# Seeding the expert loop's handshake semaphores from the accumulator memsets, with every dependent wait shifted by one

A Trainium2 kernel in raw Bass, reviewed for correctness before it was run.

## The reference

~~~python
import jax, jax.numpy as jnp
from jax import lax
import numpy as np
D_MODEL = 1024
BATCH = 1
SEQ = 256
DEPTH = 1
DEC_BATCH = 8
DEC_SEQ = 4
PAST_LEN = 2048
PAGE_SIZE = 128
MIX_WIDTH = D_MODEL
GDN_HEADS = 4
GDN_DK = 128
GDN_DV = MIX_WIDTH // 2 // GDN_HEADS
GLA_HEADS = 4
GLA_DK = 64
GLA_DV = (MIX_WIDTH - GDN_HEADS * GDN_DV) // GLA_HEADS
GLA_GATE_RANK = 16
GLA_GATE_NORMALIZER = 16.0
CONV_WIDTH = 4
CHUNK = 64
N_EXPERTS = 32
TOP_K = 4
D_FF = D_MODEL
SWIGLU_LIMIT = 7.0
SWIGLU_ALPHA = 1.702
MOE_BLOCK = 128
RMS_EPS = 1e-6
L2_EPS = 1e-6
GDN_QK_W = GDN_HEADS * GDN_DK
GDN_V_W = GDN_HEADS * GDN_DV
GDN_CONV_CH = 2 * GDN_QK_W + GDN_V_W
GLA_QK_W = GLA_HEADS * GLA_DK
GLA_V_W = GLA_HEADS * GLA_DV
IN_SPLITS = (GDN_CONV_CH, GDN_V_W, GDN_HEADS, GDN_HEADS, GLA_QK_W, GLA_QK_W, GLA_V_W, GLA_V_W, GLA_GATE_RANK)
IN_DIM = sum(IN_SPLITS)
kernel_name = "hymba_gdn_gla_moe_step"
def rmsnorm(x, w):
    xf = x.astype(jnp.float32)
    y = xf * lax.rsqrt(jnp.mean(xf * xf, axis=-1, keepdims=True) + RMS_EPS)
    return (y * w.astype(jnp.float32)).astype(x.dtype)
def gated_rmsnorm(o, w, z):
    of = o.astype(jnp.float32)
    y = of * lax.rsqrt(jnp.mean(of * of, axis=-1, keepdims=True) + RMS_EPS)
    return y * w.astype(jnp.float32) * jax.nn.silu(z.astype(jnp.float32))
def l2norm(x):
    return x * lax.rsqrt(jnp.sum(x * x, axis=-1, keepdims=True) + L2_EPS)
def split_cols(t, sizes):
    out, off = [], 0
    for s in sizes:
        out.append(t[..., off:off + s])
        off += s
    return out
def to_heads(t, n_heads):
    b, s, w = t.shape
    return t.reshape(b, s, n_heads, w // n_heads).transpose(0, 2, 1, 3)
def pad_time(t, pad):
    widths = [(0, 0)] * t.ndim
    widths[2] = (0, pad)
    return jnp.pad(t, widths)
def causal_conv(u, buf, w):
    t_len = u.shape[1]
    xc = jnp.concatenate([buf.astype(u.dtype), u], axis=1)
    out = xc[:, 0:t_len] * w[0]
    for i in range(1, CONV_WIDTH):
        out = out + xc[:, i:i + t_len] * w[i]
    return jax.nn.silu(out), xc[:, -(CONV_WIDTH - 1):]
def gated_delta_rule(q, k, v, g, beta, s0):
    b, h, t_len, dk = q.shape
    dv = v.shape[-1]
    c = min(CHUNK, t_len)
    pad = (-t_len) % c
    if pad:
        q, k, v, g, beta = (pad_time(a, pad) for a in (q, k, v, g, beta))
    n = (t_len + pad) // c
    q = q.reshape(b, h, n, c, dk)
    k = k.reshape(b, h, n, c, dk)
    v = v.reshape(b, h, n, c, dv)
    g_cum = jnp.cumsum(g.reshape(b, h, n, c), axis=-1)
    beta = beta.reshape(b, h, n, c)
    tril = jnp.tril(jnp.ones((c, c), bool))
    strict = jnp.tril(jnp.ones((c, c), bool), -1)
    decay = jnp.exp(jnp.where(tril, g_cum[..., :, None] - g_cum[..., None, :], -jnp.inf))
    kb = k * beta[..., None]
    vb = v * beta[..., None]
    m = jnp.where(strict, jnp.einsum('bhnid,bhnjd->bhnij', kb, k) * decay, 0.0)
    eye = jnp.eye(c, dtype=m.dtype)
    t_inv = lax.linalg.triangular_solve(eye + m, jnp.broadcast_to(eye, m.shape), left_side=True,
                                        lower=True, unit_diagonal=True)
    u = jnp.einsum('bhnij,bhnjd->bhnid', t_inv, vb)
    w = jnp.einsum('bhnij,bhnjd->bhnid', t_inv, kb * jnp.exp(g_cum)[..., None])
    a_intra = jnp.einsum('bhnid,bhnjd->bhnij', q, k) * decay
    def step(s, inp):
        q_c, k_c, u_c, w_c, gc_c, a_c = inp
        v_new = u_c - jnp.einsum('bhcd,bhde->bhce', w_c, s)
        o = jnp.einsum('bhcd,bhde->bhce', q_c * jnp.exp(gc_c)[..., None], s) + \
            jnp.einsum('bhij,bhje->bhie', a_c, v_new)
        g_last = gc_c[..., -1]
        s = s * jnp.exp(g_last)[..., None, None] + \
            jnp.einsum('bhcd,bhce->bhde', k_c * jnp.exp(g_last[..., None] - gc_c)[..., None], v_new)
        return s, o
    xs = tuple(jnp.moveaxis(a, 2, 0) for a in (q, k, u, w, g_cum, a_intra))
    s_fin, o = lax.scan(step, s0, xs)
    o = jnp.moveaxis(o, 0, 2).reshape(b, h, n * c, dv)[:, :, :t_len]
    return o, s_fin
def gla_chunked(q, k, v, gk, s0):
    b, h, t_len, dk = q.shape
    dv = v.shape[-1]
    c = min(CHUNK, t_len)
    pad = (-t_len) % c
    if pad:
        q, k, v, gk = (pad_time(a, pad) for a in (q, k, v, gk))
    n = (t_len + pad) // c
    q = q.reshape(b, h, n, c, dk)
    k = k.reshape(b, h, n, c, dk)
    v = v.reshape(b, h, n, c, dv)
    b_cum = jnp.cumsum(gk.reshape(b, h, n, c, dk), axis=-2)
    tril = jnp.tril(jnp.ones((c, c), bool))[:, :, None]
    def step(s, inp):
        q_c, k_c, v_c, b_c = inp
        o_inter = jnp.einsum('bhcd,bhde->bhce', q_c * jnp.exp(b_c), s)
        dec = jnp.exp(jnp.where(tril, b_c[:, :, :, None, :] - b_c[:, :, None, :, :], -jnp.inf))
        a = jnp.einsum('bhid,bhjd,bhijd->bhij', q_c, k_c, dec)
        o = o_inter + jnp.einsum('bhij,bhje->bhie', a, v_c)
        b_last = b_c[:, :, -1]
        s = jnp.exp(b_last)[..., None] * s + \
            jnp.einsum('bhcd,bhce->bhde', k_c * jnp.exp(b_last[:, :, None] - b_c), v_c)
        return s, o
    xs = tuple(jnp.moveaxis(a, 2, 0) for a in (q, k, v, b_cum))
    s_fin, o = lax.scan(step, s0, xs)
    o = jnp.moveaxis(o, 0, 2).reshape(b, h, n * c, dv)[:, :, :t_len]
    return o, s_fin
def token_mixers(h, conv_buf, s_gdn, s_gla, w_in, conv_w, gdn_a_log, gdn_dt_bias, gdn_norm_w,
                 gla_gk_w, gla_gk_b, gla_norm_w, w_out):
    f32 = jnp.float32
    b, t_len, _ = h.shape
    proj = h @ w_in
    qkv_raw, gdn_z, gdn_a, gdn_b, gla_q, gla_k, gla_v, gla_g, gla_lr = split_cols(proj, IN_SPLITS)
    qkv, conv_new = causal_conv(qkv_raw, conv_buf, conv_w)
    q, k, v = split_cols(qkv.astype(f32), (GDN_QK_W, GDN_QK_W, GDN_V_W))
    q = l2norm(to_heads(q, GDN_HEADS)) * (GDN_DK ** -0.5)
    k = l2norm(to_heads(k, GDN_HEADS))
    v = to_heads(v, GDN_HEADS)
    beta = jax.nn.sigmoid(gdn_b.astype(f32)).transpose(0, 2, 1)
    g = (-jnp.exp(gdn_a_log.astype(f32)) *
         jax.nn.softplus(gdn_a.astype(f32) + gdn_dt_bias.astype(f32))).transpose(0, 2, 1)
    o_gdn, s_gdn_new = gated_delta_rule(q, k, v, g, beta, s_gdn.astype(f32))
    o_gdn = gated_rmsnorm(o_gdn.transpose(0, 2, 1, 3), gdn_norm_w,
                          gdn_z.reshape(b, t_len, GDN_HEADS, GDN_DV)).reshape(b, t_len, GDN_V_W)
    gk = jax.nn.log_sigmoid((gla_lr @ gla_gk_w + gla_gk_b).astype(f32)) / GLA_GATE_NORMALIZER
    o_gla, s_gla_new = gla_chunked(to_heads(gla_q.astype(f32), GLA_HEADS) * (GLA_DK ** -0.5),
                                   to_heads(gla_k.astype(f32), GLA_HEADS),
                                   to_heads(gla_v.astype(f32), GLA_HEADS),
                                   to_heads(gk, GLA_HEADS), s_gla.astype(f32))
    o_gla = gated_rmsnorm(o_gla.transpose(0, 2, 1, 3), gla_norm_w,
                          gla_g.reshape(b, t_len, GLA_HEADS, GLA_DV)).reshape(b, t_len, GLA_V_W)
    out = jnp.concatenate([o_gdn, o_gla], axis=-1).astype(h.dtype) @ w_out
    return (out, conv_new.astype(conv_buf.dtype), s_gdn_new.astype(s_gdn.dtype),
            s_gla_new.astype(s_gla.dtype))
def moe(x2d, w_router, b_router, w_up, b_up, w_down, b_down):
    f32 = jnp.float32
    n_tok, d = x2d.shape
    logits = x2d.astype(f32) @ w_router.astype(f32) + b_router.astype(f32)
    top_v, top_i = lax.top_k(logits, TOP_K)
    gates = jax.nn.softmax(top_v, axis=-1)
    n_assign = n_tok * TOP_K
    flat_e = top_i.reshape(-1)
    flat_tok = jnp.arange(n_assign, dtype=jnp.int32) // TOP_K
    flat_g = gates.reshape(-1)
    order = jnp.argsort(flat_e)
    se = flat_e[order]
    counts = jnp.bincount(flat_e, length=N_EXPERTS)
    padded = (counts + MOE_BLOCK - 1) // MOE_BLOCK * MOE_BLOCK
    pend = jnp.cumsum(padded)
    pstart = pend - padded
    ustart = jnp.cumsum(counts) - counts
    dest = pstart[se] + (jnp.arange(n_assign, dtype=jnp.int32) - ustart[se])
    n_rows = (n_assign + MOE_BLOCK - 1) // MOE_BLOCK * MOE_BLOCK + N_EXPERTS * MOE_BLOCK
    n_blocks = n_rows // MOE_BLOCK
    row_tok = jnp.full((n_rows,), n_tok, jnp.int32).at[dest].set(flat_tok[order])
    row_gate = jnp.zeros((n_rows,), f32).at[dest].set(flat_g[order])
    block_e = jnp.minimum(jnp.searchsorted(pend, jnp.arange(n_blocks) * MOE_BLOCK, side='right'),
                          N_EXPERTS - 1)
    x_pad = jnp.concatenate([x2d, jnp.zeros((1, d), x2d.dtype)], axis=0)
    xb = x_pad[row_tok].reshape(n_blocks, MOE_BLOCK, d)
    def expert_block(args):
        xe, e = args
        gu = xe @ w_up[e] + b_up[e]
        gate = jnp.minimum(gu[:, :D_FF], SWIGLU_LIMIT)
        up = jnp.clip(gu[:, D_FF:], -SWIGLU_LIMIT, SWIGLU_LIMIT)
        act = (up + 1.0) * gate * jax.nn.sigmoid(SWIGLU_ALPHA * gate)
        return act @ w_down[e] + b_down[e]
    yb = lax.map(expert_block, (xb, block_e)).reshape(n_rows, d)
    out = jnp.zeros((n_tok + 1, d), f32).at[row_tok].add(yb.astype(f32) * row_gate[:, None])
    return out[:n_tok].astype(x2d.dtype)
def trunk(x, conv_st, gdn_st, gla_st, rms_mix_w, w_in, conv_w, gdn_a_log, gdn_dt_bias, gdn_norm_w,
          gla_gk_w, gla_gk_b, gla_norm_w, w_out, rms_ffn_w, w_router, b_router, w_up, b_up,
          w_down, b_down, rms_final_w):
    convs, gdns, glas = [], [], []
    for l in range(DEPTH):
        mix, c_new, g_new, a_new = token_mixers(
            rmsnorm(x, rms_mix_w[l]), conv_st[l], gdn_st[l], gla_st[l], w_in[l], conv_w[l],
            gdn_a_log[l], gdn_dt_bias[l], gdn_norm_w[l], gla_gk_w[l], gla_gk_b[l], gla_norm_w[l], w_out[l])
        x = x + mix
        b, t_len, d = x.shape
        x = x + moe(rmsnorm(x, rms_ffn_w[l]).reshape(b * t_len, d), w_router[l], b_router[l],
                    w_up[l], b_up[l], w_down[l], b_down[l]).reshape(b, t_len, d)
        convs.append(c_new)
        gdns.append(g_new)
        glas.append(a_new)
    return rmsnorm(x, rms_final_w), jnp.stack(convs), jnp.stack(gdns), jnp.stack(glas)
def setup_inputs(seed: int = 0) -> dict:
    key = jax.random.key(seed)
    ks = jax.random.split(key, 24)
    f32 = jnp.float32
    L, D = DEPTH, D_MODEL
    def nrm(k, shape, scale):
        return jax.random.normal(k, shape, f32) * scale
    dt = jnp.exp(jax.random.uniform(ks[9], (L, GDN_HEADS), f32, np.log(1e-3), np.log(1e-1)))
    return {
        "x_prompt": nrm(ks[0], (BATCH, SEQ, D), 1.0),
        "x_sample": nrm(ks[1], (DEC_BATCH, DEC_SEQ, D), 1.0),
        "state_gdn_conv": nrm(ks[2], (L, DEC_BATCH, CONV_WIDTH - 1, GDN_CONV_CH), 1.0),
        "state_gdn": nrm(ks[3], (L, DEC_BATCH, GDN_HEADS, GDN_DK, GDN_DV), 0.1),
        "state_gla": nrm(ks[4], (L, DEC_BATCH, GLA_HEADS, GLA_DK, GLA_DV), 0.1),
        "rms_mix_w": 1.0 + nrm(ks[5], (L, D), 0.02),
        "w_in": nrm(ks[6], (L, D, IN_DIM), D ** -0.5),
        "conv_w": nrm(ks[7], (L, CONV_WIDTH, GDN_CONV_CH), CONV_WIDTH ** -0.5),
        "gdn_a_log": jnp.log(jax.random.uniform(ks[8], (L, GDN_HEADS), f32, 1.0, 16.0)),
        "gdn_dt_bias": dt + jnp.log(-jnp.expm1(-dt)),
        "gdn_norm_w": 1.0 + nrm(ks[10], (L, GDN_DV), 0.02),
        "gla_gk_w": nrm(ks[11], (L, GLA_GATE_RANK, GLA_QK_W), GLA_GATE_RANK ** -0.5),
        "gla_gk_b": nrm(ks[12], (L, GLA_QK_W), 0.01),
        "gla_norm_w": 1.0 + nrm(ks[13], (L, GLA_DV), 0.02),
        "w_out": nrm(ks[14], (L, MIX_WIDTH, D), MIX_WIDTH ** -0.5),
        "rms_ffn_w": 1.0 + nrm(ks[15], (L, D), 0.02),
        "w_router": nrm(ks[16], (L, D, N_EXPERTS), D ** -0.5),
        "b_router": nrm(ks[17], (L, N_EXPERTS), 0.01),
        "w_up": nrm(ks[18], (L, N_EXPERTS, D, 2 * D_FF), D ** -0.5),
        "b_up": nrm(ks[19], (L, N_EXPERTS, 2 * D_FF), 0.01),
        "w_down": nrm(ks[20], (L, N_EXPERTS, D_FF, D), D_FF ** -0.5),
        "b_down": nrm(ks[21], (L, N_EXPERTS, D), 0.01),
        "rms_final_w": 1.0 + nrm(ks[22], (D,), 0.02),
    }
def reference(x_prompt, x_sample, state_gdn_conv, state_gdn, state_gla, rms_mix_w, w_in, conv_w,
              gdn_a_log, gdn_dt_bias, gdn_norm_w, gla_gk_w, gla_gk_b, gla_norm_w, w_out, rms_ffn_w,
              w_router, b_router, w_up, b_up, w_down, b_down, rms_final_w):
    bp = x_prompt.shape[0]
    conv0 = jnp.zeros((DEPTH, bp) + state_gdn_conv.shape[2:], state_gdn_conv.dtype)
    gdn0 = jnp.zeros((DEPTH, bp) + state_gdn.shape[2:], state_gdn.dtype)
    gla0 = jnp.zeros((DEPTH, bp) + state_gla.shape[2:], state_gla.dtype)
    y_prompt, conv_prompt, gdn_prompt, gla_prompt = trunk(
        x_prompt, conv0, gdn0, gla0, rms_mix_w, w_in, conv_w, gdn_a_log, gdn_dt_bias, gdn_norm_w,
        gla_gk_w, gla_gk_b, gla_norm_w, w_out, rms_ffn_w, w_router, b_router, w_up, b_up, w_down,
        b_down, rms_final_w)
    y_sample, conv_sample, gdn_sample, gla_sample = trunk(
        x_sample, state_gdn_conv, state_gdn, state_gla, rms_mix_w, w_in, conv_w, gdn_a_log,
        gdn_dt_bias, gdn_norm_w, gla_gk_w, gla_gk_b, gla_norm_w, w_out, rms_ffn_w, w_router,
        b_router, w_up, b_up, w_down, b_down, rms_final_w)
    return (y_prompt, y_sample, conv_prompt, gdn_prompt, gla_prompt, conv_sample, gdn_sample, gla_sample)
_drawn_inputs = setup_inputs
def setup_inputs(seed=0):
    import zlib
    import numpy as np
    out = dict(_drawn_inputs(seed))
    spreads = {}
    factors = {'gla_gk_b': 8.0,
     'b_up': 8.0,
     'b_down': 8.0,
     'rms_final_w': 22.633,
     'gdn_norm_w': 2.668,
     'b_router': 2.724,
     'gla_norm_w': 2.707}
    for name, (base, spread) in spreads.items():
        noise = np.random.default_rng([zlib.crc32(name.encode()), seed]).standard_normal(out[name].shape)
        drawn = base * np.exp(spread * noise) if base else spread * noise
        out[name] = __import__('jax').numpy.asarray(drawn.astype(out[name].dtype))
    for name, factor in factors.items():
        out[name] = (out[name] * factor).astype(out[name].dtype)
    return out
~~~

## The kernel before

This version passed the check below.

Parts that the change does not touch are left out, as marked.

~~~python
from contextlib import ExitStack
import concourse.bass as bass
from concourse import mybir
P = 128
F32 = mybir.dt.float32
I32 = mybir.dt.int32
ALU = mybir.AluOpType
ACT = mybir.ActivationFunctionType
AX_X = mybir.AxisListType.X
D = 1024
KT = D // P
SEQ, NB, NS = 256, 8, 4
SMP = NB * NS
T = SEQ + SMP
NTT = 3
TN = [P, P, SMP]
TO = [0, P, 2 * P]
H = 4
QK = 512
CH = 3 * QK
HEAD = 3
RAW = HEAD + SEQ + NB * (HEAD + NS)
CW = RAW - HEAD
LEVELS = 7
E_N, TOPK, FF = 32, 4, 1024
CAP = 64
PAIRS = E_N // 2
EPS = 1e-6
NEG = -3.0e38
C_Z, C_A, C_B = 1536, 2048, 2052
C_GQ, C_GV, C_GG, C_LR = 2056, 2568, 3080, 3592
def program(nc, a, o):
    ctx = ExitStack()
    with ctx:
        def sb(name, shape, dt=F32):
            return ctx.enter_context(nc.sbuf_tensor(name, shape, dt))
        def sem(name):
            return ctx.enter_context(nc.semaphore(name))
        bank = [ctx.enter_context(nc.psum_tensor(f"bank{i}", [P, 512], F32)) for i in range(8)]
# ... lines 40 to 49 left out
        UNIT = 4096
# ... lines 51 to 54 left out
        KQ = cut(ring, S3, 2, H, T)
# ... lines 56 to 58 left out
        AT = cut(ring, S3 + 4608, 2 * H, P)
        ATs = cut(ring, S3 + 5632, H, SMP)
        U = cut(ring, S3 + 5760, 2 * H, P)
# ... lines 62 to 64 left out
        Y = cut(ring, S3 + 8064, 2 * H, P)
# ... lines 66 to 74 left out
        AG = cut(ring, S3 + 8064, 2 * H, P)
# ... lines 76 to 89 left out
        xeT = cut(xb, 0, KT, P)
        yr = xb[:, D:2 * D]
        yT = cut(xb, 2 * D, KT, P)
        hT = sb("hT", [P, KT, T])
        zg = sb("zg", [P, KT, T])
        zf = zg[:].rearrange("p a b -> p (a b)")
        gu = cut(zf, 0, 2, 4, CAP)
        aT = cut(zf, 512, 8, CAP)
        sg = cut(zf, 1024, 4, CAP)
        G = cut(zf, 1280, 3, P)
        GG = cut(zf, 1664, 3, P)
# ... lines 101 to 122 left out
        S = bTf[:, 0:T]
# ... lines 124 to 170 left out
        names = """ld_x ld_vec ld_gate ld_cst ld_sm ld_bias ld_st ld_router w_in1 w_in2
# ... lines 172 to 180 left out
            st_ok p_csr csr_ok out_done ld_ffn ld_fin lg_ok tri_ok rnd_ok G_ok
            p_gat p_up p_yd p_ty p_sc p_S w_used gu_rd gu_ok act_ok
            yb_ok sc_ok xe_ok yr_ok S_ok sig_ok ld_w0 ld_w1 ld_w2 ld_w3
            ld_w4 ld_w5 st_out st_out2 pp_ok pos_next acc_ok gexp_ok gu_cl ta_ok
            bp_ok ss3_ok rs3_in rs3_ok p_fin fin_x y_fin""".split()
        WSLOT = [3, 4, 2, 1, 5, 0]
        INV = [(l, t) for l in range(1, LEVELS) for t in ((0, 1, 2) if l == 1 else (0, 1))]
# ... lines 188 to 383 left out
        def _(pe):
# ... lines 385 to 404 left out
            def project(u):
                wait(pe, f"w_in{1 + u % 2}", 16 * (u // 2 + 1))
                w = slot[1 + u % 2].rearrange("p (k n) -> p k n", k=KT)
                for n in range(4):
                    at = 1 + 4 * u + n
                    wait(pe, "proj_ok", at - 3)
                    for k in range(KT):
                        i = pe.matmul(bank[at % 4][:, 0:T], w[:, k, n * P:(n + 1) * P], hT[:, k, :],
                                      start=k == 0, stop=k == KT - 1)
                    c.tick(i, "p_proj")
# ... lines 415 to 429 left out
            for k in range(KT):
                i = pe.matmul(bank[0][0:80, 0:T], wsm[:, k, :], hT[:, k, :], start=k == 0, stop=k == KT - 1)
            c.tick(i, "p_proj")
            project(0)
# ... lines 434 to 608 left out
                    at = 2 * t + j
                    wait(pe, "oT_ok", at - 1)
                    for h in range(H):
                        i = turn(bank[at % 2][:, h * n:(h + 1) * n], ot[0:n, t, (4 * j + h) * P:(4 * j + h + 1) * P], n)
                    c.tick(i, "p_oT")
            wait(pe, "oT_ok", 6)
            for u in range(2):
                wait(pe, "w_out", 16 * (u + 1)) if u == 0 else wait(pe, "w_out2", 16)
                w = slot[2 - u].rearrange("p (k n) -> p k n", k=KT)
                for n in range(4):
                    at = 29 + 4 * u + n
                    wait(pe, "proj_ok", at - 3)
                    for k in range(KT):
                        i = pe.matmul(bank[at % 4][:, 0:T], w[:, k, n * P:(n + 1) * P], zg[:, k, :],
                                      start=k == 0, stop=k == KT - 1)
                    c.tick(i, "p_proj")
            for h in range(6):
                wait(pe, "kdm_ok", h + 1)
                b0 = (4, 6)[h % 2]
                wait(pe, "st_ok", h - 1)
                for b in range(NB):
                    ob_ = bank[b0 + b // 4]
                    cols = slice((b % 4) * P, (b % 4) * P + P)
                    if h < 4:
                        i = pe.matmul(ob_[:, cols], kdm[0:SMP, b, :], vn[0:SMP, 2, h * P:(h + 1) * P], start=True, stop=True)
                    else:
                        for r in range(2):
                            hh = 2 * (h - 4) + r
                            i = pe.matmul(ob_[64 * r:64 * r + 64, cols], kdm[0:SMP, b, 64 * r:64 * r + 64],
                                          vg[0:SMP, 2, hh * P:(hh + 1) * P], start=True, stop=True)
                c.tick(i, "p_up_s")
            wait(pe, "proj_ok", 37)
            wait(pe, "st_ok", 6)
            for t in range(NTT):
                for j in range(2):
                    at = 2 * t + j
                    wait(pe, "x2_ok", at - 3)
                    for n in range(4):
                        i = turn(bank[4 + at % 4][0:TN[t], n * P:(n + 1) * P], hT[:, 4 * j + n, TO[t]:TO[t] + TN[t]], P)
                    c.tick(i, "p_x2")
            wait(pe, "xn_ok", 3)
            for k in range(KT):
                wait(pe, "xnT_ok", k - 3)
                for t in range(NTT):
                    i = turn(bank[k % 4][:, TO[t]:TO[t] + TN[t]], ot[0:TN[t], t, k * P:(k + 1) * P], TN[t])
                c.tick(i, "p_xnT")
            wait(pe, "xnT_ok", 8)
            wait(pe, "ld_router", 32)
            for t in range(NTT):
                for k in range(KT):
                    i = pe.matmul(bank[4][0:TN[t], E_N * t:E_N * (t + 1)], hT[:, k, TO[t]:TO[t] + TN[t]], wr[:, k, :],
                                  start=k == 0, stop=k == KT - 1)
            c.tick(i, "p_lg")
            wait(pe, "route_ok", 1)
            wait(pe, "tri_ok", 2)
            sel = lambda t: selm[0:TN[t], E_N * t:E_N * (t + 1)]
            for t in range(NTT):
                for t2 in range(t + 1):
                    lhs = ones[0:TN[t2], 0:TN[t]] if t2 < t else tri[0:TN[t], 0:TN[t]]
                    pe.matmul(bank[5][0:TN[t], E_N * t:E_N * (t + 1)], lhs, sel(t2), start=t2 == 0, stop=t2 == t)
            for t in range(NTT):
                i = pe.matmul(bank[6][0:32, 0:E_N], ones[0:TN[t], 0:32], sel(t), start=t == 0, stop=t == NTT - 1)
            c.tick(i, "p_pos")
            def rows_of_y(w):
                pe.wait_ge(sems["yb_ok"], w * 2)
                pe.wait_ge(sems["yr_ok"], w * 2)
                for j in range(2):
                    for n in range(4):
                        i = turn(bank[5 + j][:, n * P:(n + 1) * P], yT[:, 4 * j + n, :], P)
                    i.then_inc(sems["p_ty"], 1)
            def scatter(w):
                pe.wait_ge(sems["yr_ok"], w * 2 + 2)
                for d in range(KT):
                    if d >= 2:
                        pe.wait_ge(sems["sc_ok"], w * 8 + (d - 1))
                    pe.matmul(bank[(7, 3)[d % 2]][:, 0:T], yr[:, d * P:(d + 1) * P], S, start=True, stop=True).then_inc(sems["p_sc"], 1)
            def up_half(i, q, hf):
                for kh in range(2):
                    u = 2 * hf + kh
                    pe.wait_ge(sems[f"ld_w{u}"], i * 128 + 64 * (q + 1))
                    w = slot[WSLOT[u]].rearrange("p (k n) -> p k n", k=4)
                    for n in range(8):
                        for kk in range(4):
                            k = 4 * kh + kk
                            last = pe.matmul(bank[hf][:, n * CAP:(n + 1) * CAP], w[:, kk, n * P:(n + 1) * P],
                                             xeT[:, k, q * CAP:(q + 1) * CAP], start=n == 0 and k == 0, stop=k == KT - 1,
                                             skip_group_check=True)
                    if kh == 0:
                        last.then_inc(sems["w_used"], 1)
                    else:
                        last.then_inc(sems["p_up"], 1)
            def down(i, q):
                for hf in range(2):
                    u = 4 + hf
                    pe.wait_ge(sems["act_ok"], i * 4 + (2 * q + hf + 1))
                    pe.wait_ge(sems[f"ld_w{u}"], i * 32 + 16 * (q + 1))
                    w = slot[WSLOT[u]].rearrange("p (k n) -> p k n", k=4)
                    for kk in range(4):
                        k = 4 * hf + kk
                        for n in range(8):
                            last = pe.matmul(bank[2][:, n * CAP:(n + 1) * CAP], w[:, kk, n * P:(n + 1) * P], aT[:, k, :],
                                             start=n == 0 and k == 0, stop=k == KT - 1, skip_group_check=True)
                    if hf == 0:
                        last.then_inc(sems["w_used"], 1)
                    else:
                        last.then_inc(sems["p_yd"], 1)
            wait(pe, "rnd_ok", 1)
            wait(pe, "acc_ok", 1)
            rounds = pe.value_load(rnd[0:1, 0:1], min_val=1, max_val=5)
            with pe.Fori(0, rounds * PAIRS) as i:
                pe.wait_ge(sems["G_ok"], i * 2 + 1)
                pe.wait_ge(sems["sc_ok"], i * 8)
                pe.wait_ge(sems["S_ok"], i)
                for j in range(2):
                    for n in range(4):
                        d = 4 * j + n
                        for t in range(NTT):
                            last = pe.matmul(bank[3 + j][:, n * P:(n + 1) * P], ot[0:TN[t], t, d * P:(d + 1) * P], G[0:TN[t], t, :],
                                             start=t == 0, stop=t == NTT - 1)
                    last.then_inc(sems["p_gat"], 1)
                pe.wait_ge(sems["xe_ok"], i * 2 + 2)
                up_half(i, 0, 0)
                rows_of_y(i)
                up_half(i, 0, 1)
                scatter(i)
                pe.wait_ge(sems["G_ok"], i * 2 + 2)
                for t in range(NTT):
                    last = turn(bank[4][:, TO[t]:TO[t] + TN[t]], GG[0:TN[t], t, :], TN[t])
                last.then_inc(sems["p_S"], 1)
                down(i, 0)
                up_half(i, 1, 0)
                up_half(i, 1, 1)
                pe.wait_ge(sems["yb_ok"], i * 2 + 1)
                down(i, 1)
            total = rounds * PAIRS
            pe.wait_ge(sems["S_ok"], total)
            pe.wait_ge(sems["sc_ok"], total * 8)
            rows_of_y(total)
            scatter(total)
            pe.wait_ge(sems["sc_ok"], total * 8 + 8)
            for t in range(NTT):
                for j in range(2):
                    at = 2 * t + j
                    wait(pe, "fin_x", at - 3)
                    for n in range(4):
                        i = turn(bank[at % 4][0:TN[t], n * P:(n + 1) * P], hT[:, 4 * j + n, TO[t]:TO[t] + TN[t]], P)
                    c.tick(i, "p_fin")
        @block.vector
        def _(v):
            c = Count(v)
            v.memset(wsm[:, :, 4:32], 0.0)
            c.done(v.memset(wsm[:, :, 36:64], 0.0), "v_step")
            v.memset(ss[:], 1.0)
            v.memset(ss8[:], 1.0)
            v.memset(mhalf[:], -0.5)
            v.memset(gb[:], 0.0)
            v.memset(resets[:], 1.0)
            c.done(v.memset(gt[:], 0.0), "v_step")
            c.done(v.memset(resets[:, 0:SEQ:P], 0.0), "v_step")
            c.done(v.memset(resets[:, SEQ:T:NS], 0.0), "v_step")
            c.done(v.memset(rst[:], 1.0), "rst_in")
            wait(v, "ss_ok", 3)
            c.done(v.tensor_scalar(rst[:], ss[:], 1.0 / D, EPS, ALU.mult, ALU.add), "rst_in")
            wait(v, "rst_ok", 1)
            for t in range(NTT):
                n = TN[t]
                c.done(v.tensor_scalar(xt[0:n, t, :], xt[0:n, t, :], rst[0:n, t:t + 1], None, ALU.mult), "h_ok")
            wait(v, "p_vec", 1)
            c.done(v.tensor_copy(vecT[:], bank[7][:, 0:60]), "vec_ok")
            for k in range(KT):
                wait(v, "p_hT", k + 1)
                c.done(v.tensor_scalar(hT[:, k, :], bank[k % 4][:, 0:T], vecT[:, k:k + 1], None, ALU.mult), "hT_ok")
            wait(v, "p_cT", 1)
            c.done(v.tensor_copy(cT[:].rearrange("p a b -> p (a b)"), bank[4][:, 0:288]), "cT_ok")
            wait(v, "p_bias", 1)
            c.done(v.tensor_copy(biasT[:, 0:4, :].rearrange("p a b -> p (a b)"), bank[5][:]), "bias_ok")
            c.done(v.tensor_copy(biasT[:, 4:6, :].rearrange("p a b -> p (a b)"), bank[6][:, 0:256]), "bias_ok")
            wait(v, "proj_ok", 1)
            wait(v, "ld_gate", 48)
            c.done(v.tensor_scalar(gtmp[0:4, 0, :], sm[0:4, :], gate2[:, 1:2], None, ALU.add), "v_step")
            c.tick(v.scalar_tensor_tensor(out=gtmp[0:4, 1, :], in0=gtmp[0:4, 0, :], scalar=-1.0, in1=gtmp[0:4, 0, :],
                                          op0=ALU.mult, op1=ALU.max), "gate_x")
            def conv(u):
                wait(v, "proj_ok", 1 + 4 * (u + 1))
                hist = cT[:, 4 * u:4 * u + 4, :]
                c.done(v.memset(raw[:, :, 0:HEAD], 0.0), "v_step")
                for n in range(4):
                    c.done(v.tensor_copy(samples(raw[:, n, HEAD + SEQ:RAW])[:, :, 0:HEAD], samples(hist[:, n, :])), "v_step")
                for i in range(4):
                    for n in range(4):
                        w = vecT[:, 8 + 12 * i + 4 * u + n:9 + 12 * i + 4 * u + n]
                        if i == 0:
                            c.done(v.tensor_scalar(ce[:, n, 0:CW], raw[:, n, 0:CW], w, None, ALU.mult), "v_step")
                        else:
                            c.done(v.scalar_tensor_tensor(out=ce[:, n, 0:CW], in0=raw[:, n, i:i + CW], scalar=w,
                                                          in1=ce[:, n, 0:CW], op0=ALU.mult, op1=ALU.add), "v_step")
                c.tick(v.memset(ss[:, 0:1], 1.0), "conv_lin")
                wait(v, "conv_sig", u + 1)
                e = raw[:, :, 0:CW]
                c.done(v.tensor_tensor(convT[:, :, 0:SEQ], ce[:, :, 0:SEQ], e[:, :, 0:SEQ], ALU.mult), "v_step")
                at = HEAD + SEQ
                for n in range(4):
                    r = lambda b: b[:, n, at:RAW].rearrange("p (b j) -> p b j", b=NB)[:, :, 0:NS]
                    i = v.tensor_tensor(convT[:, n, SEQ:T].rearrange("p (b j) -> p b j", b=NB), r(ce), r(raw), ALU.mult)
# ... lines 813 to 1039 left out
                    z = zg[:, 4 * j:4 * j + 4, TO[t]:TO[t] + n]
                    c.done(v.scalar_tensor_tensor(out=z, in0=bank[j][:, 0:4 * n].rearrange("p (h i) -> p h i", h=H), scalar=vecT[:, 58 + j:59 + j],
                                                  in1=z, op0=ALU.mult, op1=ALU.mult), "oT_ok")
            for h in range(6):
                wait(v, "p_up_s", h + 1)
                wait(v, "dec_ok", h + 1)
                for k in range(2):
                    st = sgs[:, 4 * k:4 * k + 4, h, :] if h < 4 else sls[:, h - 4, 4 * k:4 * k + 4, :]
                    i = v.tensor_tensor(st, st, bank[(4, 6)[h % 2] + k][:].rearrange("p (b d) -> p b d", b=4), ALU.add)
                c.done(i, "st_ok")
            wait(v, "x_again", 32)
            for t in range(NTT):
                for j in range(2):
                    at = 2 * t + j
                    wait(v, "p_x2", at + 1)
                    d = x2[0:TN[t], t, 512 * j:512 * (j + 1)]
                    c.done(v.tensor_tensor(d, d, bank[4 + at % 4][0:TN[t], :], ALU.add), "x2_ok")
            wait(v, "ss2_ok", 3)
            c.done(v.tensor_scalar(rst[:], ss[:], 1.0 / D, EPS, ALU.mult, ALU.add), "rs2_in")
            wait(v, "rst_ok", 2)
            wait(v, "ld_ffn", 16)
            for t in range(NTT):
                n = TN[t]
                c.done(v.scalar_tensor_tensor(out=ot[0:n, t, :], in0=x2[0:n, t, :], scalar=rst[0:n, t:t + 1], in1=wbc[0:n], op0=ALU.mult, op1=ALU.mult), "xn_ok")
            v.memset(lg[:], 0.0)
            v.memset(r32[:], 1.0)
            c.done(v.memset(selm[:], 0.0), "v_step")
            c.done(v.memset(r32[:, 0:3 * E_N:E_N], 0.0), "v_step")
            wait(v, "p_lg", 1)
            for t in range(NTT):
                n = TN[t]
                c.done(v.tensor_tensor(lg[0:n, E_N * t:E_N * (t + 1)], bank[4][0:n, E_N * t:E_N * (t + 1)], brt[0:n], ALU.add), "lg_ok")
            for t in range(NTT):
                c.done(v.max(m8[:, t, :], lg[:, E_N * t:E_N * (t + 1)]), "v_step")
            e3 = lambda ap: ap[:].rearrange("p (t e) -> p t e", t=3)
            c3 = lambda ap: bc(ap, P, 3, E_N)
            m1, m4 = m8[:, :, 0:1], m8[:, :, 3:4]
            c.done(v.tensor_tensor(e3(gates), e3(lg), c3(m1), ALU.subtract), "lg_ok")
            c.done(v.tensor_tensor(e3(gts), e3(lg), c3(m4), ALU.is_gt), "v_step")
            c.done(v.tensor_tensor(e3(eqs), e3(lg), c3(m4), ALU.is_equal), "v_step")
            c.done(v.tensor_reduce(ndd[:], e3(gts), AX_X, ALU.add), "v_step")
            c.done(v.tensor_scalar(ndd[:], ndd[:], -1.0, float(TOPK), ALU.mult, ALU.add), "v_step")
            c.done(v.tensor_tensor_scan(pre[:], r32[:], eqs[:], 0.0, ALU.mult, ALU.add), "v_step")
            c.done(v.tensor_tensor(e3(pre), e3(pre), c3(ndd[:].unsqueeze(2)), ALU.is_le), "v_step")
            c.done(v.tensor_tensor(eqs[:], eqs[:], pre[:], ALU.mult), "v_step")
            c.done(v.tensor_tensor(selm[:], gts[:], eqs[:], ALU.add), "route_ok")
            wait(v, "gexp_ok", 1)
            c.done(v.tensor_tensor(gates[:], gates[:], selm[:], ALU.mult), "v_step")
            c.done(v.tensor_reduce(den[:], e3(gates), AX_X, ALU.add), "v_step")
            c.done(v.reciprocal(den[:], den[:]), "v_step")
            c.done(v.tensor_tensor(e3(gates), e3(gates), c3(den[:].unsqueeze(2)), ALU.mult), "v_step")
            c.done(v.memset(posm[:], 0.0), "v_step")
            wait(v, "p_pos", 1)
            for t in range(NTT):
                n = TN[t]
                cols = slice(E_N * t, E_N * (t + 1))
                c.done(v.scalar_tensor_tensor(out=posm[0:n, cols], in0=bank[5][0:n, cols], scalar=1.0, in1=selm[0:n, cols], op0=ALU.add, op1=ALU.mult), "v_step")
            c.done(v.tensor_scalar(posm[:], posm[:], -1.0, None, ALU.add), "v_step")
            c.done(v.tensor_reduce(cnt[0:1, 0:1], bank[6][0:1, 0:E_N], AX_X, ALU.max), "v_step")
            for k in range(4):
                c.done(v.tensor_scalar(cgt[0:1, k:k + 1], cnt[0:1, 0:1], float(CAP * (k + 1)), None, ALU.is_gt), "v_step")
            c.done(v.tensor_reduce(cnt[0:1, 1:2], cgt[0:1, :], AX_X, ALU.add), "v_step")
            c.done(v.tensor_scalar(cnt[0:1, 1:2], cnt[0:1, 1:2], 1.0, None, ALU.add), "v_step")
            c.done(v.tensor_copy(rnd[:], cnt[0:1, 1:2]), "rnd_ok")
            v.memset(hT[:], 0.0)
            v.memset(yT, 0.0)
            c.done(v.memset(S, 0.0), "acc_ok")
            rounds = v.value_load(rnd[0:1, 0:1], min_val=1, max_val=5)
            bflat = biasT[:].rearrange("p a b -> p (a b)")
            def swiglu(i, q, hf):
                at = 2 * q + hf + 1
                v.wait_ge(sems["p_up"], i * 4 + at)
                v.tensor_tensor(gu, bank[hf][:].rearrange("p (g j c) -> p g j c", g=2, j=4),
                                bc(bup[:, q, :, hf, :].unsqueeze(3), P, 2, 4, CAP), ALU.add).then_inc(sems["gu_rd"], 1)
                v.wait_ge(sems["gu_rd"], i * 4 + at)
                v.tensor_scalar(gu[:, 0], gu[:, 0], 7.0, None, ALU.min).then_inc(sems["gu_ok"], 1)
                v.tensor_scalar(gu[:, 1], gu[:, 1], 7.0, -7.0, ALU.min, ALU.max).then_inc(sems["gu_cl"], 1)
                v.wait_ge(sems["gu_ok"], i * 4 + at)
                v.wait_ge(sems["gu_cl"], i * 4 + at)
                v.scalar_tensor_tensor(out=ta, in0=gu[:, 1], scalar=1.0, in1=gu[:, 0], op0=ALU.add, op1=ALU.mult).then_inc(sems["ta_ok"], 1)
                v.wait_ge(sems["ta_ok"], i * 4 + at)
                v.wait_ge(sems["sig_ok"], i * 4 + at)
                v.tensor_tensor(aT[:, 4 * hf:4 * hf + 4, :], ta, sg, ALU.mult).then_inc(sems["act_ok"], 1)
                v.wait_ge(sems["act_ok"], i * 4 + at)
            def gain(w):
                for d in range(KT):
                    v.wait_ge(sems["p_sc"], w * 8 + (d + 1))
                    v.tensor_tensor(hT[:, d, :], hT[:, d, :], bank[(7, 3)[d % 2]][:, 0:T], ALU.add).then_inc(sems["sc_ok"], 1)
            def out_rows(i, q):
                v.wait_ge(sems["p_yd"], i * 2 + (q + 1))
                v.tensor_tensor(yT[:, :, CAP * q:CAP * (q + 1)], bank[2][:].rearrange("p (n c) -> p n c", n=8),
                                bc(bdn[:, q, :].unsqueeze(2), P, 8, CAP), ALU.add).then_inc(sems["yb_ok"], 1)
                v.wait_ge(sems["yb_ok"], i * 2 + (q + 1))
            pos3 = posm[:].rearrange("p (t e) -> p t e", t=3)
            gat3 = gates[:].rearrange("p (t e) -> p t e", t=3)
            two = lambda ap: ap.rearrange("p (q c) -> p q c", q=2)
            wait(v, "tri_ok", 2)
            with v.Fori(0, rounds) as r:
                with v.Fori(0, PAIRS) as p:
                    i = r * PAIRS + p
                    v.tensor_copy(bup[:].rearrange("p q g h j -> p (q g h j)"), bflat[:, bass.ds(p * 32, 32)]).then_inc(sems["bp_ok"], 1)
                    v.tensor_copy(bdn[:].rearrange("p q n -> p (q n)"), bflat[:, bass.ds(p * 16 + 512, 16)]).then_inc(sems["bp_ok"], 1)
                    v.tensor_copy(pp[:], pos3[:, :, bass.ds(p * 2, 2)]).then_inc(sems["pp_ok"], 1)
                    v.tensor_copy(gp2[:], gat3[:, :, bass.ds(p * 2, 2)]).then_inc(sems["pp_ok"], 1)
                    v.wait_ge(sems["bp_ok"], i * 2 + 2)
                    v.wait_ge(sems["pp_ok"], i * 2 + 2)
                    v.wait_ge(sems["p_S"], i)
                    for t in range(NTT):
                        n = TN[t]
                        last = v.tensor_tensor(two(G[0:n, t, :]), bc(slots_io[0:n].unsqueeze(1), n, 2, CAP), bc(pp[0:n, t, :].unsqueeze(2), n, 2, CAP), ALU.is_equal)
                    last.then_inc(sems["G_ok"], 1)
                    v.wait_ge(sems["G_ok"], i * 2 + 1)
                    for t in range(NTT):
                        n = TN[t]
                        last = v.tensor_tensor(two(GG[0:n, t, :]), two(G[0:n, t, :]), bc(gp2[0:n, t, :].unsqueeze(2), n, 2, CAP), ALU.mult)
                    last.then_inc(sems["G_ok"], 1)
                    swiglu(i, 0, 0)
                    gain(i)
                    swiglu(i, 0, 1)
                    out_rows(i, 0)
                    swiglu(i, 1, 0)
                    swiglu(i, 1, 1)
                    out_rows(i, 1)
                v.tensor_scalar(posm[:], posm[:], float(CAP), None, ALU.subtract).then_inc(sems["pos_next"], 1)
                v.wait_ge(sems["pos_next"], r + 1)
            total = rounds * PAIRS
            gain(total)
            for t in range(NTT):
                n = TN[t]
                for j in range(2):
                    at = 2 * t + j
                    wait(v, "p_fin", at + 1)
                    d = x2[0:n, t, 512 * j:512 * (j + 1)]
                    c.done(v.tensor_tensor(d, d, bank[at % 4][0:n, :], ALU.add), "fin_x")
            wait(v, "ss3_ok", 3)
            c.done(v.tensor_scalar(rst[:], ss[:], 1.0 / D, EPS, ALU.mult, ALU.add), "rs3_in")
            wait(v, "rs3_ok", 1)
            wait(v, "ld_fin", 16)
            for t in range(NTT):
                n = TN[t]
                c.tick(v.scalar_tensor_tensor(out=x2[0:n, t, :], in0=x2[0:n, t, :], scalar=rst[0:n, t:t + 1], in1=wbc[0:n], op0=ALU.mult, op1=ALU.mult), "y_fin")
        @block.scalar
        def _(act):
            c = Count(act)
            wait(act, "ld_x", 32)
            wait(act, "v_step", 2)
            for t in range(NTT):
                n = TN[t]
                c.done(act.activation(ot[0:n, t, :], xt[0:n, t, :], ACT.Square, accum_out=ss[0:n, t:t + 1]), "ss_ok")
            def land(at, n_mm=1):
                wait(act, "p_proj", at + 1)
                return bank[at % 4]
            b = land(0)
            c.done(act.copy(sm[:], b[0:80, 0:T]), "proj_ok")
            wait(act, "gate_x", 1)
            c.done(act.activation(gtmp[0:4, 1, :], gtmp[0:4, 1, :], ACT.Exp, scale=-1.0), "gate_e")
            c.done(act.activation(gtmp[32:36, 0, :], sm[32:36, :], ACT.Exp, scale=-1.0), "gate_e")
            c.done(act.activation(gate2[:, 2:3], gate2[:, 0:1], ACT.Exp), "gate_e")
            c.done(act.activation(gtmp[0:4, 1, :], gtmp[0:4, 1, :], ACT.Ln, bias=1.0), "gate_l")
            for u in range(3):
                wait(act, "conv_ok", u)
                wait(act, "cs_ok", u)
                for n in range(4):
                    at = 1 + 4 * u + n
                    b = land(at)
                    act.copy(raw[:, n, HEAD:HEAD + SEQ], b[:, 0:SEQ])
                    c.tick(act.copy(samples(raw[:, n, HEAD + SEQ:RAW])[:, :, HEAD:], samples(b[:, SEQ:T])), "proj_ok")
                wait(act, "conv_lin", u + 1)
                wait(act, "cs_ok", u + 1)
                c.tick(act.activation(raw[:, :, 0:CW], ce[:, :, 0:CW], ACT.Sigmoid), "conv_sig")
            for n in range(4):
# ... lines 1211 to 1234 left out
                n = TN[t]
                for j in range(3):
                    at = 3 * t + j
                    wait(act, "p_qkT", at + 1)
                    dst = (KQ[:, 0], KQ[:, 1], kbT)[j][:, :, TO[t]:TO[t] + n]
                    c.tick(act.copy(dst, bank[4 + at % 4][:, 0:H * n].rearrange("p (h i) -> p h i", h=H)), "qkT_ok")
            for t in range(NTT):
                wait(act, "di_ok", t + 1)
                c.tick(act.activation(Dtt[t], Dtt[t], ACT.Exp), "dexp_ok")
            wait(act, "di_ok", 4)
            c.tick(act.activation(egl[:], egl[:], ACT.Exp), "dexp_ok")
            wait(act, "out_done", 32)
            for k, (l, t) in enumerate(INV):
                n = TN[t]
                wait(act, "p_y", k + 1)
                c.tick(act.copy(Yt[t], bank[(0, 3, 7)[t]][0:n, 0:H * n].rearrange("p (h i) -> p h i", h=H)), "y_ok")
            wait(act, "p_smp", 1)
            c.done(act.copy(skT[:].rearrange("p a b -> p (a b)"), bank[7][:, 0:256]), "smk_ok")
            for l in range(LEVELS):
                n = T if l < 2 else SEQ
                wait(act, "g_abs", l + 1)
                c.tick(act.activation(gE[:, :, 0:n], gE[:, :, 0:n], ACT.Exp), "g_exp")
            wait(act, "g_lvl", LEVELS)
            c.tick(act.activation(gE, bT, ACT.Exp), "ebl_ok")
            c.done(act.copy(ebl[:, :, 2:10], bT[:, :, SEQ + NS - 1:T:NS]), "gt_exp")
            c.done(act.activation(ebl[:], ebl[:], ACT.Exp), "ebl_ok")
            wait(act, "g_abs", LEVELS + 2)
            c.tick(act.activation(gE, gE, ACT.Exp), "ebl_ok")
            wait(act, "p_gkd", 1)
            for t in range(NTT):
                n = TN[t]
                c.tick(act.copy(kdg[0:n, t, :], bank[t][0:n, 0:256]), "kdg_ok")
            wait(act, "p_gs", 1)
            for r in range(2):
                c.tick(act.copy(skT[:, r, 0:64], bank[r][:, 0:64]), "gsT_ok")
            for n in range(8):
                at = 29 + n
                b = land(at)
                c.tick(act.copy(hT[:, n, :], b[:, 0:T]), "proj_ok")
            for t in range(NTT):
                n = TN[t]
                wait(act, "x2_ok", 2 * t + 2)
                c.tick(act.activation(zf[0:n, 0:D], x2[0:n, t, :], ACT.Square, accum_out=ss[0:n, t:t + 1]), "ss2_ok")
                wait(act, "ss2_ok", t + 1)
            for k in range(KT):
                wait(act, "p_xnT", k + 1)
                c.tick(act.copy(hT[:, k, :], bank[k % 4][:, 0:T]), "xnT_ok")
            wait(act, "lg_ok", 4)
            c.tick(act.activation(gates[:], gates[:], ACT.Exp), "gexp_ok")
            wait(act, "rnd_ok", 1)
            rounds = act.value_load(rnd[0:1, 0:1], min_val=1, max_val=5)
            def sigmoid(i, at):
                act.wait_ge(sems["gu_ok"], i * 4 + at)
                act.activation(sg, gu[:, 0], ACT.Sigmoid, scale=1.702).then_inc(sems["sig_ok"], 1)
            def y_rows(w):
                for j in range(2):
                    act.wait_ge(sems["p_ty"], w * 2 + (j + 1))
                    act.copy(yr[:, 512 * j:512 * (j + 1)], bank[5 + j][:]).then_inc(sems["yr_ok"], 1)
            with act.Fori(0, rounds * PAIRS) as i:
                for j in range(2):
                    act.wait_ge(sems["p_gat"], i * 2 + (j + 1))
                    act.copy(xeT[:, 4 * j:4 * j + 4, :].rearrange("p a b -> p (a b)"), bank[3 + j][:]).then_inc(sems["xe_ok"], 1)
                sigmoid(i, 1)
                y_rows(i)
                act.wait_ge(sems["p_S"], i + 1)
                act.copy(S, bank[4][:, 0:T]).then_inc(sems["S_ok"], 1)
                sigmoid(i, 2)
                sigmoid(i, 3)
                sigmoid(i, 4)
            y_rows(rounds * PAIRS)
            for t in range(NTT):
                n = TN[t]
                wait(act, "fin_x", 2 * t + 2)
                c.tick(act.activation(zf[0:n, 0:D], x2[0:n, t, :], ACT.Square, accum_out=ss[0:n, t:t + 1]), "ss3_ok")
                wait(act, "ss3_ok", t + 1)
_INS = ["x_prompt", "x_sample", "state_gdn_conv", "state_gdn", "state_gla", "rms_mix_w", "w_in", "conv_w",
        "gdn_a_log", "gdn_dt_bias", "gdn_norm_w", "gla_gk_w", "gla_gk_b", "gla_norm_w", "w_out", "rms_ffn_w",
        "w_router", "b_router", "w_up", "b_up", "w_down", "b_down", "rms_final_w"]
_OUTS = [(1, 256, 1024), (8, 4, 1024), (1, 1, 3, 1536), (1, 1, 4, 128, 128), (1, 1, 4, 64, 128),
         (1, 8, 3, 1536), (1, 8, 4, 128, 128), (1, 8, 4, 64, 128)]
def kernel(**inputs):
    import numpy as _np
    import concourse.bacc as _bacc
    from concourse import mybir as _mybir
    from concourse.bass_utils import run_bass_kernel_spmd as _run
    nc = _bacc.Bacc("TRN2", target_bir_lowering=False, num_devices=1)
    arrays, args = {}, {}
    for name in _INS:
        x = _np.ascontiguousarray(inputs[name])
        arrays[f"in_{name}"] = x
        args[name] = nc.dram_tensor(f"in_{name}", x.shape, _mybir.dt.from_np(x.dtype), kind="ExternalInput").ap()
    outs = [nc.dram_tensor(f"out_{i}", s, _mybir.dt.float32, kind="ExternalOutput").ap() for i, s in enumerate(_OUTS)]
    program(nc, args, outs)
    r = _run(nc, [arrays], core_ids=[0])
    return tuple(r.results[0][f"out_{i}"] for i in range(len(_OUTS)))
~~~

## The change

Before the expert loop, the vector engine zeroes the output accumulator, the expert-row buffers and the scatter matrix. Instead of one `acc_ok` signal for the set, each memset now gives the first increment of one of the loop's semaphores: `sc_ok`, `yb_ok`, `S_ok`, `yr_ok` and `p_S`. Each wait on those semaphores inside and after the loop is raised by one. Trip 0 then waits on real events like every other trip, and `yr` and `gu` also start as zeros.

~~~diff
--- before.py
+++ after.py
@@ -669,19 +669,19 @@
             for t in range(NTT):
                 i = pe.matmul(bank[6][0:32, 0:E_N], ones[0:TN[t], 0:32], sel(t), start=t == 0, stop=t == NTT - 1)
             c.tick(i, "p_pos")
             def rows_of_y(w):
-                pe.wait_ge(sems["yb_ok"], w * 2)
-                pe.wait_ge(sems["yr_ok"], w * 2)
+                pe.wait_ge(sems["yb_ok"], w * 2 + 1)
+                pe.wait_ge(sems["yr_ok"], w * 2 + 1)
                 for j in range(2):
                     for n in range(4):
                         i = turn(bank[5 + j][:, n * P:(n + 1) * P], yT[:, 4 * j + n, :], P)
                     i.then_inc(sems["p_ty"], 1)
             def scatter(w):
-                pe.wait_ge(sems["yr_ok"], w * 2 + 2)
+                pe.wait_ge(sems["yr_ok"], w * 2 + 3)
                 for d in range(KT):
                     if d >= 2:
-                        pe.wait_ge(sems["sc_ok"], w * 8 + (d - 1))
+                        pe.wait_ge(sems["sc_ok"], w * 8 + d)
                     pe.matmul(bank[(7, 3)[d % 2]][:, 0:T], yr[:, d * P:(d + 1) * P], S, start=True, stop=True).then_inc(sems["p_sc"], 1)
             def up_half(i, q, hf):
                 for kh in range(2):
                     u = 2 * hf + kh
@@ -712,14 +712,14 @@
                         last.then_inc(sems["w_used"], 1)
                     else:
                         last.then_inc(sems["p_yd"], 1)
             wait(pe, "rnd_ok", 1)
-            wait(pe, "acc_ok", 1)
+            wait(pe, "p_S", 1)
             rounds = pe.value_load(rnd[0:1, 0:1], min_val=1, max_val=5)
             with pe.Fori(0, rounds * PAIRS) as i:
                 pe.wait_ge(sems["G_ok"], i * 2 + 1)
-                pe.wait_ge(sems["sc_ok"], i * 8)
-                pe.wait_ge(sems["S_ok"], i)
+                pe.wait_ge(sems["sc_ok"], i * 8 + 1)
+                pe.wait_ge(sems["S_ok"], i + 1)
                 for j in range(2):
                     for n in range(4):
                         d = 4 * j + n
                         for t in range(NTT):
@@ -737,16 +737,16 @@
                 last.then_inc(sems["p_S"], 1)
                 down(i, 0)
                 up_half(i, 1, 0)
                 up_half(i, 1, 1)
-                pe.wait_ge(sems["yb_ok"], i * 2 + 1)
+                pe.wait_ge(sems["yb_ok"], i * 2 + 2)
                 down(i, 1)
             total = rounds * PAIRS
-            pe.wait_ge(sems["S_ok"], total)
-            pe.wait_ge(sems["sc_ok"], total * 8)
+            pe.wait_ge(sems["S_ok"], total + 1)
+            pe.wait_ge(sems["sc_ok"], total * 8 + 1)
             rows_of_y(total)
             scatter(total)
-            pe.wait_ge(sems["sc_ok"], total * 8 + 8)
+            pe.wait_ge(sems["sc_ok"], total * 8 + 9)
             for t in range(NTT):
                 for j in range(2):
                     at = 2 * t + j
                     wait(pe, "fin_x", at - 3)
@@ -1100,11 +1100,13 @@
                 c.done(v.tensor_scalar(cgt[0:1, k:k + 1], cnt[0:1, 0:1], float(CAP * (k + 1)), None, ALU.is_gt), "v_step")
             c.done(v.tensor_reduce(cnt[0:1, 1:2], cgt[0:1, :], AX_X, ALU.add), "v_step")
             c.done(v.tensor_scalar(cnt[0:1, 1:2], cnt[0:1, 1:2], 1.0, None, ALU.add), "v_step")
             c.done(v.tensor_copy(rnd[:], cnt[0:1, 1:2]), "rnd_ok")
-            v.memset(hT[:], 0.0)
-            v.memset(yT, 0.0)
-            c.done(v.memset(S, 0.0), "acc_ok")
+            v.memset(hT[:], 0.0).then_inc(sems["sc_ok"], 1)
+            v.memset(yT, 0.0).then_inc(sems["yb_ok"], 1)
+            v.memset(S, 0.0).then_inc(sems["S_ok"], 1)
+            v.memset(yr, 0.0).then_inc(sems["yr_ok"], 1)
+            c.done(v.memset(gu, 0.0), "p_S")
             rounds = v.value_load(rnd[0:1, 0:1], min_val=1, max_val=5)
             bflat = biasT[:].rearrange("p a b -> p (a b)")
             def swiglu(i, q, hf):
                 at = 2 * q + hf + 1
@@ -1128,9 +1130,9 @@
             def out_rows(i, q):
                 v.wait_ge(sems["p_yd"], i * 2 + (q + 1))
                 v.tensor_tensor(yT[:, :, CAP * q:CAP * (q + 1)], bank[2][:].rearrange("p (n c) -> p n c", n=8),
                                 bc(bdn[:, q, :].unsqueeze(2), P, 8, CAP), ALU.add).then_inc(sems["yb_ok"], 1)
-                v.wait_ge(sems["yb_ok"], i * 2 + (q + 1))
+                v.wait_ge(sems["yb_ok"], i * 2 + (q + 2))
             pos3 = posm[:].rearrange("p (t e) -> p t e", t=3)
             gat3 = gates[:].rearrange("p (t e) -> p t e", t=3)
             two = lambda ap: ap.rearrange("p (q c) -> p q c", q=2)
             wait(v, "tri_ok", 2)
@@ -1142,9 +1144,9 @@
                     v.tensor_copy(pp[:], pos3[:, :, bass.ds(p * 2, 2)]).then_inc(sems["pp_ok"], 1)
                     v.tensor_copy(gp2[:], gat3[:, :, bass.ds(p * 2, 2)]).then_inc(sems["pp_ok"], 1)
                     v.wait_ge(sems["bp_ok"], i * 2 + 2)
                     v.wait_ge(sems["pp_ok"], i * 2 + 2)
-                    v.wait_ge(sems["p_S"], i)
+                    v.wait_ge(sems["p_S"], i + 1)
                     for t in range(NTT):
                         n = TN[t]
                         last = v.tensor_tensor(two(G[0:n, t, :]), bc(slots_io[0:n].unsqueeze(1), n, 2, CAP), bc(pp[0:n, t, :].unsqueeze(2), n, 2, CAP), ALU.is_equal)
                     last.then_inc(sems["G_ok"], 1)
@@ -1295,9 +1297,9 @@
                     act.wait_ge(sems["p_gat"], i * 2 + (j + 1))
                     act.copy(xeT[:, 4 * j:4 * j + 4, :].rearrange("p a b -> p (a b)"), bank[3 + j][:]).then_inc(sems["xe_ok"], 1)
                 sigmoid(i, 1)
                 y_rows(i)
-                act.wait_ge(sems["p_S"], i + 1)
+                act.wait_ge(sems["p_S"], i + 2)
                 act.copy(S, bank[4][:, 0:T]).then_inc(sems["S_ok"], 1)
                 sigmoid(i, 2)
                 sigmoid(i, 3)
                 sigmoid(i, 4)
~~~

## The check

The check is the build for the chip, then a run in the instruction-level simulator with its race detector on. The run must end, and the outputs must be finite and agree with the reference within bounds. The ways it can end:

A. it passes
B. a data race: two accesses to the same memory (SBUF, PSUM or DRAM) that nothing orders, a PSUM bank conflict among them
C. a semaphore race: a wait that different increments can meet, or an increment or clear that is not ordered with a wait and can change what the wait sees
D. deadlock or hang: instructions wait on each other for ever, whether the build finds the cycle, the simulator stops, or the run times out
E. NaN or inf turns up in an output or on the way
F. wrong values: finite, but they differ from the reference by more than the check allows
G. a read of memory that was never written or still holds another tile's data, or an access out of bounds
H. the build refuses the kernel: no space, an operand or instruction that the hardware rules do not allow, or a check of the builder such as low-precision accumulation
I. the chip stops the program with an error

## The review, before the run

The risk is an off-by-one in a shifted wait, a semaphore that two engines now increment, or a new memset landing on live bytes.

**`sc_ok` (vector only).** `memset(hT)` gives 1 and each `gain` adds 8.
- At the loop head PE waits `i * 8 + 1`, which is the memset plus i full gains.
- In `scatter`, bank (7, 3)[d % 2] is reused at d ≥ 2 and needs gain d-2 done: 1 + 8w + (d-1) = 8w + d, as written.
- The tail waits `total * 8 + 1` and then `total * 8 + 9`. `gain(total)` ends at 1 + 8(total + 1), which is the same number.

**`yb_ok` (vector only).** The memset gives 1, plus two per trip.
- `rows_of_y(w)` needs 2w + 1.
- `down(i, 1)` may overwrite bank 2 only after `out_rows(i, 0)`, which is 2i + 2.
- The vector's own wait is `i * 2 + (q + 2)`. All three match.

**`yr_ok` (vector once, then ACT).** `rows_of_y(0)` waits for 1. ACT's first increment needs `p_ty`, which PE raises only after that wait, so only the memset can supply the 1. `scatter(w)` needs 1 + 2w + 2 = 2w + 3, as written.

**`S_ok` (vector once, then ACT).** PE waits `i + 1` at the head. ACT's copy for trip i waits `p_S >= i + 2`, which PE raises later in the same trip. No ACT increment can meet the earlier threshold. The tail wait of `total + 1` is right.

**`p_S` (vector once, then PE).**
- PE waits for 1 before the loop, so the vector's increment is always first.
- `c.done` on the vector also waits for 1. PE's first increment needs `G_ok`, which the vector raises after that wait.
- In the loop the vector waits `i + 1`, so G and GG are rewritten only after the previous transpose.
- ACT waits `i + 2`. PE's increment in trip i + 1 needs `S_ok >= i + 2`, so ACT has already passed its wait.

No wait on a mixed semaphore can be met by the wrong increment.

**Replacing `acc_ok`.** PE now waits `p_S` 1, raised by the last of five memsets on one in-order engine. The old code likewise signalled only on the last of its memsets. The later vector read of hT in `gain` is covered by the wait inside `c.done`. No visible wait on `acc_ok` remains. One in the omitted DMA blocks would hang, but weight loads have no reason to depend on it.

**New memset of `gu`.** It covers zf columns 0 to 511.
- ACT's Square scratch over `zf[0:n, 0:D]` was closed by `wait(v, "ss2_ok", 3)`.
- PE's reads of zg ended before `p_pos`.
- G and GG start at 1280 and 1664, and `sg` at 1024, so nothing overlaps.

**New memset of `yr`.** It covers xb columns D to 2D.
- ACT's first write follows through `p_S`, PE and `p_ty`.
- Compute engines that used xb earlier are behind `p_pos` or the other waits above it.
- The remaining doubt is an omitted DMA or gpsimd reader of that third of xb. Previously the first loop-time write there came later, after PE had waited for weights. The neighbouring yT third was already zeroed at this same point, so a live reader is unlikely.

**S reuse.** `scatter(i)` reads S before PE's transpose raises `p_S`, and ACT overwrites S only after that.

**PSUM.** Banks 3 to 7 keep their order. Vector reads of banks 5 and 6 finish before `rnd_ok`, and PE waits for that before the loop.

**Shapes and dtypes.** All memsets are fp32 SBUF views already used as operands. No uninitialised read is added, and the arithmetic is unchanged.

The place that deserves the least trust is the earlier write to `yr`, because the other tenants of xb are not shown. Next is how strictly the detector treats semaphores with two producers.

Chances: A 84%, B 4%, C 5%, D 3%, E 1%, F 1%, G 1%, H 0.5%, I 0.5%.

Forecast: A.

## The result

The version passed the check.

## Which parts matter

Each of these was run through the same check:

- the change without its part at lines 673 to 674 (from `pe.wait_ge(sems["yb_ok"], w * 2)`) of the kernel before: failed with a data race ("RaceCondition: Single-core race (core 0) / WRITE(xb) without proper synchronization with prior op READ(xb) which is PE instruction #7861, but this WRITE is only synchronized with PE instructions through #7860. / Prior Instruction I-2194 :  PE Matmult wait:S[yr_ok]>=R[PE_tmp_2190] out=[dt.float32@bank5_set:[[512, 128], [1, 128]]] in=[dt.float32@ident_set:[[128, 128], [1, 128]], dt.float32@xb_set+2048:[[3072, 128], [1, 128]]] start_tensor_calc=True stop_tensor_calc=True is_transpose=True tile_size=(128, 128) tile_position=(0, 0) ")
- the change without its part at lines 680 to 716 (from `pe.wait_ge(sems["yr_ok"], w * 2 + 2)`) of the kernel before: deadlocked ("DeadlockException: Deadlock detected! / simulate(): machine quiescent with 10 timeline(s) still parked — deadlock: /   core 0 I-1657: parked on SemWait { wait: SyncWait { sync_type: semaphore, id: 236, ant_name: Some("acc_ok"), wait_mode: sem_ge_imm, wait_value: Some(1), wait_reg: None }, receive_overhead_ns: 12 }")
- the change without its part at lines 741 to 1106 (from `pe.wait_ge(sems["yb_ok"], i * 2 + 1)`) of the kernel before: deadlocked ("DeadlockException: Deadlock detected! / simulate(): machine quiescent with 10 timeline(s) still parked — deadlock: /   core 0 I-1657: parked on SemWait { wait: SyncWait { sync_type: semaphore, id: 215, ant_name: Some("p_S"), wait_mode: sem_ge_imm, wait_value: Some(1), wait_reg: None }, receive_overhead_ns: 12 }")

## Why

The change is a shift of origin. Five memsets now supply the first increment of `sc_ok`, `yb_ok`, `S_ok`, `yr_ok` and `p_S`, and every wait on those five shown in the change rises by one. A wait left behind is met one event early.

**`yb_ok` and yT.** The vector gives 1 from `v.memset(yT, 0.0).then_inc(sems["yb_ok"], 1)` and 2 per trip from `out_rows`. So `w * 2 + 1` in `rows_of_y(w)` means that both halves of the preceding trip are written.

With the two waits in `rows_of_y` put back to `w * 2`, the run failed with a race on `xb`. The prior read is a PE transpose from `xb_set+2048` into `bank5`, which is the first block of yT. Inside the loop, the old threshold would still be covered: PE waits on `G_ok` at the trip head, and the vector raises it after `out_rows(i, 1)` of the trip before and its own wait.

After the loop there is no `G_ok`. `rows_of_y(total)` with `total * 2` is met by the memset, all earlier halves and `out_rows(total - 1, 0)`. The last write, `out_rows(total - 1, 1)`, waits only for `p_yd`, raised by the last matmul of the final `down`. The next PE matmul in code order is that first transpose. This fits "only synchronized with PE instructions through #7860" against a read at #7861. The message names no call site, so the tail is a reading of it, though a close one.

**Replacing `acc_ok`.** PE used to wait for it before the loop; it now waits `wait(pe, "p_S", 1)`. The vector raises that in `c.done(v.memset(gu, 0.0), "p_S")`, earlier than any PE increment of `p_S`, which sits inside the loop.
- With lines 680 to 716 put back, PE stands before the loop at `acc_ok`. The vector's memsets, now without that increment, never release it, and the run deadlocked.
- With lines 741 to 1106 put back, PE stands before the loop at `p_S` 1. The memsets raise `acc_ok` instead, and PE's own `p_S` increment lies behind its wait. This deadlocked too.

**Semaphores with two producers.** `yr_ok`, `S_ok` and `p_S` each get 1 from the vector and the rest from ACT or PE.
- ACT's first `yr_ok` needs `p_ty`, which PE raises after `yr_ok` ≥ 1.
- ACT's first `S_ok` needs `p_S` ≥ 2, which PE reaches after `S_ok` ≥ 1.
- PE's first `p_S` comes after its own wait for 1.

So the seed must come first in each case. The passing run agrees.

**Slips that were not run singly.**
- `w * 2 + 2` in `scatter` would be met by the seed, 2w earlier copies and one copy of this call. The blocks with d ≥ 4 could then read a half of `yr` not yet copied.
- `w * 8 + (d - 1)` there would allow PE to overwrite a bank before the gain from it.
- `i + 1` on ACT would let it copy bank 4 into S before this trip's transposes of `GG`.
- `total * 8 + 8` would leave the last add of `gain(total)` unordered with the final transposes of hT.

**What the evidence does not settle.** In the two deadlocking runs PE stops before the loop, so they prove only that seed and starting wait go together. They say nothing of the `scatter`, `down` or tail numbers that were put back with them. The shifted waits in `out_rows`, at the trip heads of PE and the vector, and in ACT were not run alone. No run isolates the memsets of `yr` and `gu` as protection of data.

## On a chip

No run on a chip is shown. The seeds rest on increments attached to the memsets themselves, and the Trainium skill, page "PSUM — Partial Sum Buffer", says that engine-attached updates fire when the instruction completes. Nothing shown tests the order under the chip's own timing.

## The review in hindsight

The forecast was right. The deciding step was to count each semaphore with its seed, with the tails of `sc_ok` and `S_ok`, and then to ask for `yr_ok`, `S_ok` and `p_S` which engine could supply the first increment. "`rows_of_y(w)` needs 2w + 1" is the number whose absence raced in a run.

The review did not say where that number matters. In the loop `G_ok` already orders the yT write; the exposed call is `rows_of_y(total)`. The review gave the tail numbers for `sc_ok` and `S_ok` but did not work the tail for `yb_ok`.

One reason has a second chain beside it: "The later vector read of hT in `gain` is covered by the wait inside `c.done`". That wait is on the `gu` memset's increment. The second chain is the hT memset's `sc_ok`, PE's wait `i * 8 + 1` at the trip head, then `p_sc`, for which `gain` waits.

The two doubts it ranked highest, the earlier write to `yr` and the detector's view of two producers, did not show up in the run.

## What to carry to other kernels

When a semaphore is given a starting increment, recount every wait on it, and count the calls after the loop on their own. A wait that other handshakes cover inside the loop can be the only order in the epilogue, as the `xb` race indicates. When a signal is replaced, move the increment and its waiter together; either one alone deadlocked here. Where two engines raise one semaphore and different increments could meet a wait, show that the second cannot raise it before the seed.
